# A change to a kernel

A Trainium2 kernel in raw Bass. Each change is traced through the code before it is run; then its result is given, and at the end why.

## The inputs

From the reference program:

~~~python
D_MODEL = 1024
BATCH = 1
SEQ = 512
DEPTH = 2
S5_WIDTH = D_MODEL // 2
S5_GROUP_CH = 16
S5_GROUPS = S5_WIDTH // S5_GROUP_CH
S5_STATE = 64
LRU_WIDTH = D_MODEL // 2
LRU_BLOCKS = 8
LRU_BLOCK_DIM = LRU_WIDTH // LRU_BLOCKS
CONV_WIDTH = 4
RG_C = 8.0
EVEN_IN = S5_WIDTH + 2 * LRU_WIDTH
EVEN_OUT = S5_WIDTH + LRU_WIDTH
MLA_HEADS = 8
Q_LORA = 384
KV_LORA = 256
NOPE_DIM = 128
ROPE_DIM = 64
V_DIM = 128
QK_DIM = NOPE_DIM + ROPE_DIM
MLA_IN = Q_LORA + KV_LORA + ROPE_DIM
ROPE_THETA = 10000.0
Q_BLOCK = 128
N_GROUPS = 8
EXPERTS_PER_GROUP = 8
N_EXPERTS = N_GROUPS * EXPERTS_PER_GROUP
TOP_K = 2
D_EXPERT = 256
MOE_BLOCK = 128
N_EVEN = (DEPTH + 1) // 2
N_ODD = DEPTH // 2
RMS_EPS = 1e-6
NEG_INF = -1e30
kernel_name = "hybrid_s5_rglru_mla_hmoe"
~~~

The reference program's inputs, by name, type and shape:

~~~text
x: float32 [1, 512, 1024]
positions: int32 [1, 512]
ev_norm: float32 [1, 1024]
ev_w_in: float32 [1, 1024, 1536]
s5_lambda_re: float32 [1, 32, 64]
s5_lambda_im: float32 [1, 32, 64]
s5_log_dt: float32 [1, 32]
s5_b_re: float32 [1, 32, 64, 16]
s5_b_im: float32 [1, 32, 64, 16]
s5_c_re: float32 [1, 32, 16, 64]
s5_c_im: float32 [1, 32, 16, 64]
s5_d: float32 [1, 32, 16]
s5_glu_w: float32 [1, 512, 512]
s5_glu_b: float32 [1, 512]
lru_conv_w: float32 [1, 4, 512]
lru_conv_b: float32 [1, 512]
lru_wa: float32 [1, 8, 64, 64]
lru_ba: float32 [1, 512]
lru_wi: float32 [1, 8, 64, 64]
lru_bi: float32 [1, 512]
lru_lambda: float32 [1, 512]
ev_w_out: float32 [1, 1024, 1024]
od_norm: float32 [1, 1024]
mla_w_in: float32 [1, 1024, 704]
mla_cq_norm: float32 [1, 384]
mla_ckv_norm: float32 [1, 256]
mla_w_uq: float32 [1, 384, 1536]
mla_w_ukv: float32 [1, 256, 2048]
mla_q_norm: float32 [1, 192]
mla_k_norm: float32 [1, 192]
mla_w_o: float32 [1, 1024, 1024]
ffn_norm: float32 [2, 1024]
moe_w_group: float32 [2, 1024, 8]
moe_b_group: float32 [2, 8]
moe_w_expert: float32 [2, 1024, 64]
moe_b_expert: float32 [2, 64]
moe_w1: float32 [2, 64, 1024, 256]
moe_w3: float32 [2, 64, 1024, 256]
moe_w2: float32 [2, 64, 256, 1024]
~~~

## The kernel

This version passes the check below. Parts that the changes do not touch are left out, as marked.

~~~python
import math
import concourse.bass as bass
from concourse import mybir
from contextlib import ExitStack
import numpy as np
F32 = mybir.dt.float32
I32 = mybir.dt.int32
ALU = mybir.AluOpType
ACT = mybir.ActivationFunctionType
AX = mybir.AxisListType
P = 128
D = 1024
T = 512
TC = T // P
KC = D // P
# ... lines 16 to 20 left out
H = 8
QL, KVL, NOPE, ROPE, VD = 384, 256, 128, 64, 128
QK = NOPE + ROPE
MLA_IN = QL + KVL + ROPE
ATT_SCALE = 1.0 / math.sqrt(QK)
NG, EG = 8, 8
NE = NG * EG
# ... lines 28 to 30 left out
ROWS = 4 * CAP
# ... lines 32 to 34 left out
NOROW = 8 * T
# ... lines 36 to 51 left out
ORDER = [0, 1, 6] + [b for i in range(4) for b in (2 + i, 7 + 3 * i, 8 + 3 * i, 9 + 3 * i)]
NP = len(ORDER)
NBLK = NP
TIMES = [(p, r) for p, b in enumerate(ORDER) for _, _, r in strips(b)]
WHEN = {r: t for t, (p, r) in enumerate(TIMES)}
PASS_AT = [p for p, r in TIMES]
C_ID, C_UP, C_ONE, C_ID2, C_MASK = 0, 128, 256, 384, 448
C_T, C_I, C_DESC, C_INVF = 576, 1088, 1120, 1128
C_LATE, C_ROW, C_WIDE, C_ID8, C_PIX = 1160, 1224, 1288, 1352, 1360
C_END = 1361
# ... lines 62 to 81 left out
        np.float32(10000.0), np.arange(0, ROPE, 2, dtype=np.float32) / np.float32(ROPE), dtype=np.float32)
    return c
def hybrid_decoder(nc, a, out):
    ctx = ExitStack()
    with ctx:
        def sb(name, shape, dt=F32):
            return ctx.enter_context(nc.sbuf_tensor(name, shape, dt))
        def sem(name):
            return ctx.enter_context(nc.semaphore(name))
        ring = [sb(f"ring{b}", [P, 3, KC * DE]) for b in range(RING)]
        x = sb("x", [P, TC, D])
        rega = sb("region_a", [P, TC * D])
        regb = sb("region_b", [P, KC * T])
        wbuf = sb("wbuf", [P, 2 * KC * 512])
        gain = sb("gain", [P, D])
        con = sb("con", [P, C_END])
        extra = sb("extra", [P, 4096])
        smalls = sb("smalls", [P, 922])
        scr = sb("scr", [P, 2944])
        blkidx = sb("blkidx", [P, NBLK], I32)
        elist = sb("elist", [1, NE], I32)
        ovi = sb("ovi", [1, OVMAX + 2], I32)
        ps = ctx.enter_context(nc.psum_tensor("ps", [P, 8, 512], F32))
# ... lines 105 to 121 left out
        hrow = [nc.dram_tensor(f"hrow{l}", [T, D], F32, kind="Internal").ap() for l in range(2)]
# ... lines 123 to 127 left out
        s_ssq, s_root = sem("s_ssq"), sem("s_root")
# ... lines 129 to 132 left out
        s_v = sem("s_v")
# ... lines 134 to 139 left out
        def vlink(ins):
            chain["v"] += 1
            ins.then_inc(s_v, 1)
            nc.vector.wait_ge(s_v, chain["v"])
        def glink(ins):
            chain["g"] += 1
            ins.then_inc(s_g, 1)
            nc.gpsimd.wait_ge(s_g, chain["g"])
# ... lines 148 to 151 left out
        V, S, G, TE = nc.vector, nc.scalar, nc.gpsimd, nc.tensor
# ... lines 153 to 159 left out
        def norm_sums(n):
            for c in range(TC):
# ... lines 162 to 164 left out
                S.activation(root[:, c:c + 1], ssq[:, c:c + 1], ACT.Sqrt, bias=eps, scale=1.0 / D)\
                    .then_inc(s_root, 1)
        def norm_scalar(n):
            for c in range(TC):
                S.wait_ge(s_tr, TC * n + c + 1)
                S.activation(hT[:, 0:4, c * P:(c + 1) * P],
                             ps[:, nbank(n, c), :].rearrange("p (k t) -> p k t", k=4), ACT.Copy).then_inc(s_eva, 1)
        def norm_rows(n, c):
            V.wait_ge(s_root, TC * n + c + 1)
# ... lines 174 to 421 left out
        def even_scalar():
            S.wait_ge(s_prm, 1)
            S.activation(s5q[1], s5q[2], ACT.Exp).then_inc(s_pra, 1)
            S.activation(mag4, s5q[2], ACT.Exp, scale=float(LC)).then_inc(s_pra, 1)
# ... lines 426 to 443 left out
            for n in range(2 * MT):
                S.wait_ge(s_s5p, UTE + n + 1)
                S.activation(wb[n // MT][:, (n % MT) * T:(n % MT + 1) * T], ps[:, ((4, 0)[n // MT] + n % MT), :],
                             ACT.Copy).then_inc(s_s5e, 1)
# ... lines 448 to 487 left out
        def lru_out(m):
# ... lines 489 to 491 left out
            S.activation(xT[:, m, 3:3 + T], ps[:, 4 + m, :], ACT.Copy).then_inc(s_pje, 1)
        def tt(o, p, q, op):
            vlink(V.tensor_tensor(o, p, q, op))
        def ts(o, p, s1, op1, s2=None, op2=None):
            if s2 is None:
                vlink(V.tensor_scalar(o, p, s1, None, op1))
            else:
                vlink(V.tensor_scalar(o, p, s1, s2, op1, op2))
# ... lines 500 to 541 left out
        def even_vector():
# ... lines 543 to 595 left out
            for dst, (p1, p2, op) in ((bd[0], (pwr, pwi, ALU.subtract)), (bd[1], (pwi, pwr, ALU.add))):
                for i in range(LC):
                    V.tensor_tensor(bt4[0][:, :, i, :], qr, up(p1, LC - 1 - i), ALU.mult)
                    ins = V.tensor_tensor(bt4[1][:, :, i, :], qi_, up(p2, LC - 1 - i), ALU.mult)
# ... lines 600 to 610 left out
            for b, (p1, p2, sign) in enumerate(((pwr, pwi, 1.0), (pwi, pwr, -1.0))):
                V.tensor_tensor(c1, each_power(cre), each_row(p1), ALU.mult)
                tt(c2, each_power(cim), each_row(p2), ALU.mult)
                for g in range(2):
                    r = slice(64 * g, 64 * g + 64)
                    ins = V.scalar_tensor_tensor(wc[b][r, :, :, 16 * g:16 * g + 16], c1[r, :, :, :], sign, c2[r, :, :, :],
# ... lines 617 to 619 left out
            def conv(m):
# ... lines 621 to 624 left out
                for j in range(3):
                    ins = V.scalar_tensor_tensor(xfT[m], xT[:, m, j:j + T], convw[j][:, m:m + 1], xfT[m],
# ... lines 627 to 683 left out
        def even_gpsimd():
# ... lines 685 to 687 left out
            G.nop().then_inc(s_xpad, 1)
            for b in range(2):
                glink(G.memset(wc[b].rearrange("p s j n -> p (s j n)"), 0.0))
            G.nop().then_inc(s_xpad, 1)
            G.dma_start(lruw, a["p_gate_w"]).then_inc(s_lw, 16)
            G.wait_ge(s_brd, 1)
            G.tensor_copy(b0[0], bd[0][:, :, LC - 1, :])
            glink(G.tensor_copy(b0[1], bd[1][:, :, LC - 1, :]))
            G.nop().then_inc(s_wc, 1)
            G.wait_ge(s_prm, 2)
            glink(G.memset(toep, 0.0))
            G.nop().then_inc(s_wc, 1)
            G.wait_ge(s_pj, MT)
            glink(G.tensor_copy(by_group(dec), mag4[:, :, None].to_broadcast([P, NS5, NC])))
            glink(G.memset(by_group(dec)[:, :, 0:1], 0.0))
            G.nop().then_inc(s_wc, 1)
            G.wait_ge(s_con, 16)
            G.wait_ge(s_par, 16 * NPAR)
            glink(G.tensor_tensor(eye32, id2[:, 0:32], id2[:, 32:64], ALU.add))
            dg = ct5[1].rearrange("p s j h -> p (s j h)")[:, 0:512].rearrange("p (s n) -> p s n", s=NS5)
            glink(G.tensor_tensor(dg, eye32[:, None, :].to_broadcast([P, NS5, 32]),
                                  dskip[:, :, None].to_broadcast([P, NS5, 32]), ALU.mult))
            G.wait_ge(s_te, 4 * LC)
            for i in range(LC):
                r = slice(32 * i, 32 * i + 32)
                ins = G.tensor_tensor(toep[r, :, 32 * i:32 * i + 32], toep[r, :, 32 * i:32 * i + 32], dg[r, :, :], ALU.add)
            glink(ins)
            G.nop().then_inc(s_wc, 1)
            for m in range(MT):
                G.wait_ge(s_lr, m + 1)
                G.wait_ge(s_pje, MT + m + 1)
                G.tensor_tensor(gT[:, m, :], iT[:, m, :], gT[:, m, :], ALU.mult).then_inc(s_yb, 1)
        HW = MLA_IN // 2
        win = [v.rearrange("p (k n) -> p k n", k=KC) for v in (r2[:, 0:KC * HW], wbuf[:, 4608:4608 + KC * HW])]
        wuq = wbuf[:, 0:3 * H * QK].rearrange("p (k n) -> p k n", k=3)
        wukv = regb[:, :].rearrange("p (k n) -> p k n", k=2)
        vbuf = rega[:, :].rearrange("p (c n) -> p c n", c=TC)
# ... lines 725 to 730 left out
        rows = [r1[:, 2560:6144], r3[:, 0:3584]]
        qif = [r[:, 0:H * QK] for r in rows]
        kif = [r[:, 1536:1536 + H * NOPE] for r in rows]
        qi = [r.rearrange("p (h d) -> p h d", h=H) for r in qif]
        ki = [r.rearrange("p (h d) -> p h d", h=H) for r in kif]
        rp = [r[:, 2560:3584].rearrange("p (h d) -> p h d", h=2 * H) for r in rows]
        sq = extra[:, 0:1536]
        cbuf = extra[:, 1536:1536 + MLA_IN]
        pr = [r3[:, 4096 + i * 512:4608 + i * 512] for i in range(4)] + [sq[:, i * 512:(i + 1) * 512] for i in range(2)]
        pT = [extra[:, 2240 + i * 512:2752 + i * 512] for i in range(3)] + [sq[:, 1024:1536]]
        SBANK = (0, 1, 2, 7)
        kro = extra[:, 3776:4032].rearrange("p (c d) -> p c d", c=TC)
        half = ROPE // 2
        rt = [cbuf[:, i * 256:(i + 1) * 256].rearrange("p (h d) -> p h d", h=H) for i in range(2)]
        scl, nscl = extra[:, 4032:4064], extra[:, 4064:4096]
# ... lines 746 to 753 left out
        css, croot, crs = small(2), small(2), small(2)
        hss, hroot, hrs, krss = small(16), small(16), small(16), small(1)
# ... lines 756 to 762 stand in the diff
        s_ct = sem("s_ct")
        s_cte = sem("s_cte")
# ... lines 765 to 787 left out
        def copied(u):
            return s_qa, u + 1
# ... lines 790 to 796 stand in the diff
                                         start=k == 0, stop=k == KC - 1)
                last.then_inc(s_c, 1)
                if c:
                    odd_ctrans(c - 1)
# ... lines 801 to 806 stand in the diff
                if u in (4, 6):
                    TE.wait_ge(s_cte, u // 2 + 1)
# ... lines 809 to 812 left out
                if kind == "q":
                    for k in range(3):
                        last = TE.matmul(bank, cT[:, k, cc], wuq[:, k, n * 512:(n + 1) * 512],
# ... lines 816 to 878 left out
        def odd_scalar():
# ... lines 880 to 903 left out
            for u, (kind, c, n) in enumerate(UNITS):
                bank = ps[:, UBANK[u % 8], :]
                S.wait_ge(s_q, u + 1)
                if kind == "q":
                    if c >= 2 and n == 0:
                        S.wait_ge(s_q, unit("t", c - 2, 5) + 1)
                    S.activation(qif[c % 2][:, n * 512:(n + 1) * 512], bank, ACT.Copy).then_inc(s_qa, 1)
# ... lines 911 to 933 left out
                if n < 2:
                    S.activation(qTn[:, 4 * n:4 * n + 4, cc], src, ACT.Copy, scale=gnq).then_inc(s_qa, 1)
                elif n in (3, 4):
                    S.activation(kTn[:, 4 * (n - 3):4 * (n - 3) + 4, cc], src, ACT.Copy, scale=gnk).then_inc(s_qa, 1)
                else:
                    S.activation((qTr, kTr)[n // 3][:, :, cc], src, ACT.Copy).then_inc(s_qa, 1)
                if n == 1 and c + 1 < TC:
                    keys_root(c + 1)
            for n in range(H * TC + 4):
# ... lines 943 to 950 left out
                if m >= 0:
# ... lines 952 to 955 left out
                    S.activation(pT[m % 4][:, 0:nk], ps[:, 3 + m % 2, 0:nk], ACT.Copy).then_inc(s_pte, 1)
        def odd_vector():
# ... lines 958 to 993 left out
            for c in range(TC):
# ... lines 995 to 1006 left out
                def turn(t):
                    return t[:, c:c + 1, :].to_broadcast([P, H, half])
                t1, t2 = q_[:, :, NOPE:NOPE + half], q_[:, :, NOPE + half:QK]
                f1, f2 = p_[:, 0:8, 0:half], p_[:, 0:8, half:ROPE]
                V.tensor_tensor(rt[0], t2, turn(qss), ALU.mult)
                V.tensor_tensor(rt[1], t1, turn(qcs), ALU.mult)
                V.tensor_tensor(f1, t1, turn(qcc), ALU.mult)
                tt(f2, t2, turn(qsc), ALU.mult)
# ... lines 1015 to 1017 left out
                vlink(V.reduce_sum(hss[:, 8:16], sq[:, 0:H * NOPE].rearrange("p (h d) -> p h d", h=H), AX.X))
# ... lines 1019 to 1023 left out
                vlink(V.reciprocal(hrs, hroot))
# ... lines 1025 to 1030 left out
            for n in range(H * TC + 7):
                if n < H * TC:
# ... lines 1033 to 1037 left out
                    vlink(V.reduce_max(mx[:, b:b + 1], bank[:, 0:nk], AX.X))
# ... lines 1039 to 1042 left out
                if 0 <= m < H * TC:
                    b = m % 3
                    V.wait_ge(s_ex, m + 1)
                    vlink(V.reciprocal(ri[:, b:b + 1], rs[:, b:b + 1]))
# ... lines 1047 to 1059 left out
        R, R2 = scr[:, 0:1024], scr[:, 1024:2048]
        t8e = R2[:, 192:224].rearrange("p (c g) -> p c g", c=TC)
        s8 = R2[:, 224:256].rearrange("p (c g) -> p c g", c=TC)
        j8 = R2[:, 256:320].rearrange("p (j c e) -> p j c e", j=2, c=TC)
        u8 = R2[:, 320:352].rearrange("p (c e) -> p c e", c=TC)
        oh = R2[:, 352:384].rearrange("p (c g) -> p c g", c=TC)
        t8 = R2[:, 384:416].rearrange("p (c g) -> p c g", c=TC)
        eg = R2[:, 416:448].rearrange("p (c g) -> p c g", c=TC)
        o1 = R2[:, 448:480].rearrange("p (c g) -> p c g", c=TC)
        o2 = R2[:, 480:512].rearrange("p (c g) -> p c g", c=TC)
        o12 = R2[:, 448:512].rearrange("p (j c e) -> p j c e", j=2, c=TC)
# ... lines 1071 to 1077 stand in the diff
        tokf, gatef = scr[:, 2368:2368 + NBLK], scr[:, 2400:2400 + NBLK]
        hid = scr[:, 2432:2432 + DE]
        hidT = scr[:, 2688:2688 + FC * ROWS].rearrange("p (f s) -> p f s", f=FC)
        ovw = R2[0:1, :].rearrange("p (i e) -> p i e", i=16)
        gmx, v1, v2, pg, g12, tm, vd = small(4), small(4), small(4), small(4), small(8), small(4), small(4)
# ... lines 1083 to 1087 left out
        xtr = regb[:, 0:KC * ROWS].rearrange("p (k s) -> p k s", k=KC)
        xin = [regb[:, 1024:2048], R]
        back = regb[:, 2048:2560].rearrange("p (c t) -> p c t", c=TC)
        yo = regb[:, 3072:4096]
# ... lines 1092 to 1098 stand in the diff
        xxtr = R[:, 512:1024].rearrange("p (k s) -> p k s", k=KC)
        xback = R2[0:XR, 0:512].rearrange("p (c t) -> p c t", c=TC)
        xtmp = R2[:, 512:768].rearrange("p (c s) -> p c s", c=TC)
        xtmp2 = R2[:, 768:1024].rearrange("p (c s) -> p c s", c=TC)
        xhid = R2[0:XR, 512:768]
# ... lines 1104 to 1115 stand in the diff
        s_lg = sem("s_lg")
        s_gu = sem("s_gu")
# ... lines 1118 to 1120 left out
        s_hst = sem("s_hst")
        s_oh0, s_fr, s_fre = sem("s_oh0"), sem("s_fr"), sem("s_fre")
        s_hot, s_tab, s_dst = sem("s_hot"), sem("s_tab"), sem("s_dst")
        s_ec, s_er, s_el = sem("s_ec"), sem("s_er"), sem("s_el")
        s_xi = [sem(f"s_xi{j}") for j in range(2)]
        s_xtp, s_xte = sem("s_xtp"), sem("s_xte")
        s_up, s_si, s_ac = sem("s_up"), sem("s_si"), sem("s_ac")
        s_ht, s_hte = sem("s_ht"), sem("s_hte")
        s_sel = sem("s_sel")
        s_dn, s_ye = sem("s_dn"), sem("s_ye")
        s_cb, s_ca = sem("s_cb"), sem("s_ca")
# ... lines 1132 to 1138 stand in the diff
            for _ in range(n):
                TE.matmul(ps[:, 7, :], ident, tcount, start=True, stop=True)
        def route_tensor(l):
# ... lines 1142 to 1161 left out
            keep_clock(5)
            TE.wait_ge(s_rt, l + 1)
            rk = ps[:, 4, 0:TC * NE]
            TE.matmul(rk, tri, mm[:, :, :], start=True, stop=False)
            for b in range(TC - 1):
                last = TE.matmul(rk[:, (b + 1) * NE:TC * NE], ones, mm[:, b:b + 1, :].to_broadcast([P, TC - 1 - b, NE]),
                                 start=False, stop=b == TC - 2)
            last.then_inc(s_rc, 1)
# ... lines 1170 to 1190 stand in the diff
            tt(t8, t8, con[:, C_DESC:C_DESC + 8][:, None, :].to_broadcast([P, TC, 8]), ALU.mult)
            vlink(V.reduce_max(tm, t8, AX.X))
            tt(oneh, t8, tm[:, :, None].to_broadcast([P, TC, 8]), ALU.is_equal)
        def of_choice(out, src):
            ohb = oh[:, :, :, None].to_broadcast([P, TC, NG, EG])
            tt(wk[:, :, :].rearrange("p c (g e) -> p c g e", g=NG), src, ohb, ALU.mult)
            vlink(V.reduce_sum(u8, wk[:, :, :].rearrange("p c (g e) -> p c e g", g=NG), AX.X))
            tt(j8, o12, u8[:, None, :, :].to_broadcast([P, 2, TC, EG]), ALU.mult)
            vlink(V.reduce_sum(out, j8.rearrange("p j c e -> p (j c) e"), AX.X))
        def by_expert(v):
            return v.rearrange("p (g e) -> p g e", g=NG)[:, None, :, :].to_broadcast([P, TC, NG, EG])
        def route_vector(l):
# ... lines 1203 to 1210 left out
            vlink(V.reduce_sum(eg, w4.rearrange("p c g e -> p c e g"), AX.X))
# ... lines 1212 to 1216 left out
               s8[:, :, None, :].to_broadcast([P, TC, NG, EG]), ALU.mult)
            V.nop().then_inc(s_rt, 1)
# ... lines 1219 to 1225 stand in the diff
            for c in range(TC):
                for e in range(2):
                    ins = V.tensor_scalar(oh0[:, c, 64 * e:64 * (e + 1)], tcount[:, 0:64], rk01[:, c, e:e + 1],
                                          mm[:, c, e:e + 1], ALU.is_equal, ALU.mult)
                ins.then_inc(s_oh0, 1)
            of_choice(rk8, rk.rearrange("p c (g e) -> p c g e", g=NG))
# ... lines 1232 to 1241 stand in the diff
            vlink(V.tensor_tensor_scan(e2, ones[:, 0:NE], e1, 0.0, ALU.mult, ALU.add))
            ts(hn, e2[:, NE - 1:NE], -(STATIC - 1.0), ALU.add)
            stt(e3, e2, 2.0, tcount[:, 0:NE], ALU.mult, ALU.subtract)
            stt(e3, e3, hn, e1, ALU.subtract, ALU.mult)
            stt(e1, e2, e2[:, NE - 1:NE], late, ALU.subtract, ALU.mult)
            tt(e3, e3, e1, ALU.subtract)
            tt(turn_of, e3, tcount[:, 0:NE], ALU.add)
            stt(wide, turn_of, STATIC + HEAVY - 0.5, two, ALU.is_lt, ALU.mult)
            ts(e1, turn_of, float(STATIC + HEAVY), ALU.min, 32.0, ALU.mult)
            stt(e1, turn_of, 32.0, e1, ALU.mult, ALU.add)
            ts(e2, turn_of, STATIC + HEAVY - 0.5, ALU.is_gt, 64.0, ALU.mult)
            tt(e1, e1, e2, ALU.add)
            tt(e1, e1, row, ALU.add)
# ... lines 1255 to 1260 stand in the diff
            stt(dest8, wide8, -8192.0, code8, ALU.mult, ALU.add)
            tt(dest8, dest8, rk8, ALU.add)
            tt(dest8, dest8, far8, ALU.add)
            ts(blk8, dest8, 1.0 / ROWS, ALU.mult, -(ROWS - 1) / (2.0 * ROWS), ALU.add)
            ts(blk8, blk8, ROUND, ALU.add)
            ts(blk8, blk8, -ROUND, ALU.add)
# ... lines 1267 to 1273 stand in the diff
            V.wait_ge(s_re, 2 * l + 2)
            vlink(V.reduce_sum(pg, t8e, AX.X))
            vlink(V.reciprocal(pg, pg))
            ts(v2, v1, 1.0, ALU.add)
# ... lines 1278 to 1297 stand in the diff
            if q:
                V.wait_ge(s_cb, 8 * n)
            V.tensor_scalar(back.rearrange("p c t -> p (c t)"), tcount, tokf[:, b:b + 1], gatef[:, b:b + 1],
                            ALU.is_equal, ALU.mult).then_inc(s_sel, 1)
        def extra_places(l):
# ... lines 1303 to 1307 left out
            vlink(V.tensor_tensor_scan(ovs, ones[:, 0:NE], ovb, 0.0, ALU.mult, ALU.add))
            tt(ovb, ovs, ovb, ALU.subtract)
            of_choice(ov8, by_expert(ovb))
            stt(ov8, ov8, float(CAP), over8, ALU.mult, ALU.add)
            stt(ovd, ov8, -float(CAP), far8, ALU.add, ALU.add)
            ts(ovd, ovd, -FAR, ALU.add)
        def extra_counts(l):
            for i in range(2):
                tt(ovw[:, :, :], ovs[0:1, None, :].to_broadcast([1, 16, NE]),
                   con[0:1, C_I + 16 * i:C_I + 16 * (i + 1)][:, :, None].to_broadcast([1, 16, NE]), ALU.is_le)
                vlink(V.reduce_sum(ovf[0:1, 16 * i:16 * (i + 1)], ovw[:, :, :], AX.X))
            ts(ovf[0:1, 0:32], ovf[0:1, 0:32], float(NE - 1), ALU.min)
            ts(ovf[0:1, 32:33], ovs[0:1, NE - 1:NE], 0.5, ALU.mult, 0.25, ALU.add)
            ts(ovf[0:1, 32:33], ovf[0:1, 32:33], ROUND, ALU.add)
            ts(ovf[0:1, 32:33], ovf[0:1, 32:33], -ROUND, ALU.add)
            vlink(V.tensor_copy(ovi[0:1, :], ovf[0:1, :]))
            V.nop().then_inc(s_ov, 1)
        def route_scalar(l):
# ... lines 1326 to 1333 stand in the diff
            return xin[j].rearrange("p (q k) -> p k q", k=KC)[:, k, :]
        def up_weights(b, k):
            return w13[b].rearrange("p a (k f) -> p k a f", k=KC)[:, k, :, :]
# ... lines 1337 to 1339 left out
        def gather(n):
            l, q = n // NP, n % NP
            if q > 1:
                G.wait_ge(s_xtp, 2 * (n - 1))
            b = ORDER[q]
# ... lines 1345 to 1350 stand in the diff
                gather(NP * l + q)
        def te_rows(n):
            l, q = n // NP, n % NP
            if q:
# ... lines 1355 to 1375 stand in the diff
            TE.wait_ge(s_ac, n + 1)
            if n:
# ... lines 1378 to 1381 left out
        def te_down(n):
            l, q = n // NP, n % NP
            TE.wait_ge(s_hte, n + 1)
            for r, t in strip_slots(q):
                TE.wait_ge(s_w2[t % SLOTS], 16 * turn(l, t))
            if n:
                TE.wait_ge(s_ca, 8 * n)
            for nh in range(2):
                for f in range(FC):
                    at = f * D + nh * 512
                    for r, t in strip_slots(q):
                        last = TE.matmul(ps[r, 6 + nh, :], hidT[:, f, r], w2[t % SLOTS][:, at:at + 512],
                                         start=f == 0, stop=f == FC - 1)
                last.then_inc(s_dn, 1)
        def te_combine(n):
            TE.wait_ge(s_ye, 2 * n + 2)
            TE.wait_ge(s_sel, n + 1)
            for i in range(8):
                if 8 * n + i > 3:
                    TE.wait_ge(s_ca, 8 * n + i - 3)
                TE.matmul(ps[:, SUMS[i % 4], :], back[:, i // 2, :], yo[:, (i % 2) * 512:(i % 2 + 1) * 512],
# ... lines 1403 to 1424 stand in the diff
                S.activation(xtr[:, 4:8, :].rearrange("p k s -> p (k s)"), ps[:, 1, :], ACT.Copy).then_inc(s_xte, 1)
            def gate(n):
                S.wait_ge(s_up, n + 1)
# ... lines 1428 to 1430 left out
            def yout(n):
# ... lines 1432 to 1434 left out
                S.activation(yo[:, 512:1024], ps[:, 7, :], ACT.Copy).then_inc(s_ye, 1)
            rows(NP * l)
# ... lines 1437 to 1445 stand in the diff
            V.wait_ge(s_cb, 8 * n + i + 1)
            xs = x[:, i // 2, (i % 2) * 512:(i % 2 + 1) * 512]
            V.tensor_tensor(xs, ps[:, SUMS[i % 4], :], xs, ALU.add).then_inc(s_ca, 1)
        def moe_vector(l):
            def rows(n):
                V.wait_ge(s_xtp, 2 * n + 1)
                if n:
                    V.wait_ge(s_up, n)
                V.tensor_copy(xtr[:, 0:4, :].rearrange("p k s -> p (k s)"), ps[:, 0, :]).then_inc(s_xte, 1)
# ... lines 1455 to 1467 left out
            def all_added(n):
                if n:
                    V.wait_ge(s_ca, 8 * n)
                for c in range(TC):
                    added(n, 2 * c)
# ... lines 1473 to 1492 stand in the diff
                    extra_counts(l)
                if q >= NP - 2:
                    all_added(n)
                if q == NP - 2:
# ... lines 1497 to 1501 left out
        def up_weights_load(b, w, e, s):
            for n, name in enumerate(("moe_w1", "moe_w3")):
                src = a[name][w][bass.ds(e, 1), :, :].rearrange("a (p k) f -> p (a k f)", k=KC)
                nc.sync.dma_start(w13[b][:, n, :], src).then_inc(s, 16)
        def down_weights_load(b, w, e, s):
# ... lines 1507 to 1513 stand in the diff
            SP = nc.sync
            SP.wait_ge(s_el, l + 1)
            for q in range(NP):
                todo = []
                for t in range(STATIC, NE):
                    if PASS_AT[t] == q:
                        r = TIMES[t][1]
# ... lines 1521 to 1528 stand in the diff
        OG, OT, OX, OUP, OSI, OAC, OHT, OHE, ODN, OYE = range(1, 11)
        STEPS = 18
        OVPAIR = (OVMAX + 1) // 2
        def overflow(eng, l):
            eng.wait_ge(s_ov, l + 1)
            return eng.value_load(ovi[0:1, 32:33], min_val=0, max_val=OVPAIR)
        def extra_blocks(eng, l, nov, body):
            n = NP * l + NP - 2
            with eng.If(0 < nov):
# ... lines 1538 to 1543 stand in the diff
        def extra_tensor(l, nov):
            st = s_ostep[l]
            def body(i):
# ... lines 1547 to 1557 left out
                TE.wait_ge(s_ow[l], 96 * (i + 1))
                TE.sem_inc(s_gate4, 1)
# ... lines 1560 to 1566 stand in the diff
                TE.sem_inc(s_gate4, 1)
                for f in range(FC):
# ... lines 1569 to 1572 left out
                for nh in range(2):
                    for f in range(FC):
                        for g in range(2):
                            r = slice(CAP * g, CAP * (g + 1))
                            at = f * D + nh * 512
                            last = TE.matmul(ps[r, 6 + nh, :], xhidT[:, f, r], w2[4 + g][:, at:at + 512],
                                             start=f == 0, stop=f == FC - 1)
                last.then_inc(st, 1)
                for c in range(TC):
                    TE.wait_ge(st, STEPS * i + OYE + 2 * c)
                    TE.sem_inc(s_gate4, 1)
                    for nh in range(2):
                        last = TE.matmul(ps[:, 6 + nh, :], xback[:, c, :], xyo[:, nh * 512:(nh + 1) * 512],
# ... lines 1586 to 1596 left out
        def extra_vector(l, nov):
            st = s_ostep[l]
            def body(i):
# ... lines 1600 to 1604 left out
                xlink(l, V.tensor_tensor(xhotg, xhot, each(g12, 0), ALU.mult), i, 2)
                xlink(l, V.tensor_tensor(xtmp2, xtmp, each(g12, 1), ALU.mult), i, 3)
                xlink(l, V.tensor_tensor(xhotg, xhotg, xtmp2, ALU.add), i, 4)
                xlink(l, V.tensor_tensor(xhot, xhot, xtmp, ALU.add), i, 5)
                xlink(l, V.tensor_scalar(ovd, ovd, -float(XR), None, ALU.add), i, 6)
                V.nop().then_inc(st, 1)
                V.wait_ge(st, STEPS * i + OT)
                for b in range(2):
                    V.tensor_copy(xxtr[:, 4 * b:4 * b + 4, :],
# ... lines 1614 to 1630 left out
        def extra_sync(l):
            SP = nc.sync
# ... lines 1633 to 1643 stand in the diff
        NPAR = 2
        block = ctx.enter_context(nc.Block())
        @block.sync
        def _(sp):
            for c in range(TC):
                sp.dma_start(x[:, c, :], a["x"][c * P:(c + 1) * P, :]).then_inc(s_x[c], 16)
                if c == 0:
                    sp.dma_start(con[:, 0:P], a["p_const"][:, 0:P]).then_inc(s_id, 16)
            wv = a["ev_w_in"].rearrange("(p k) n -> p k n", k=KC)
            sp.dma_start(wcol[0], wv[:, :, 0:512]).then_inc(s_ev_x[0], 16)
            sp.dma_start(con[:, P:C_END], a["p_const"][:, P:C_END]).then_inc(s_con, 16)
            sp.dma_start(wcol[1], wv[:, :, 512:1024]).then_inc(s_ev_x[1], 16)
            sp.wait_ge(s_s5p, LC)
            sp.dma_start(wcol[0], wv[:, :, 1024:1536]).then_inc(s_ev_x[2], 16)
            wo = a["ev_w_out"].rearrange("(k p) n -> p k n", p=P)
            sp.wait_ge(s_pj, 2 * MT)
            sp.dma_start(glu, a["p_glu_w"]).then_inc(s_gw, 16)
            sp.wait_ge(s_cy, MT)
            for n in range(2):
                sp.dma_start(wout0[n], wo[:, :, n * 512:(n + 1) * 512]).then_inc(s_wb[n], 16)
            sp.wait_ge(s_yb, MT)
# ... lines 1665 to 1668 left out
            sp.wait_ge(s_op, 8)
# ... lines 1670 to 1672 left out
            down_load(0, 5)
            moe_sync(0)
# ... lines 1675 to 1684 stand in the diff
            wo = a["mla_w_o"].rearrange("(k p) n -> p k n", p=P)
            for n in range(2):
                sp.dma_start(wout[n], wo[:, :, n * 512:(n + 1) * 512]).then_inc(s_wb[n], 16)
            sp.wait_ge(s_sc, H * TC)
# ... lines 1689 to 1693 left out
            sp.wait_ge(s_op, 9)
            up_load(1, 5)
            sp.wait_ge(s_op, 16)
# ... lines 1697 to 1701 left out
            sp.wait_ge(s_out, 16 * TC)
# ... lines 1703 to 1737 left out
        def _(act):
# ... lines 1739 to 1746 left out
            for l in range(2):
                norm_scalar(1 + 2 * l)
                for c in range(TC):
                    act.wait_ge(s_h, TC * (2 * l + 1) + c + 1)
                    act.dma_start(hrow[l][c * P:(c + 1) * P, :], h[:, c, :]).then_inc(s_hst, 16)
                route_scalar(l)
                moe_scalar(l)
                if l:
                    for c in range(TC):
                        act.wait_ge(s_ca, 8 * (2 * NP - 1) + 2 * c + 2)
# ... lines 1757 to 1839 left out
~~~

## The check

Each version is built for the chip and then run in the instruction-level simulator with its race detector on. The run must end, and the outputs must be finite and agree with the reference within bounds. A version can fail by a data race, a semaphore race, a deadlock, NaN or inf, wrong values, a read of memory that it has not written, or a refusal by the build. The simulator fills memory that was never written with NaN and refuses most reads of bytes that still belong to an earlier tile.

## Change 1, to the kernel above

~~~diff
--- before.py
+++ after.py
@@ -756,7 +756,7 @@
         mx, nb, rs, ri = small(3), small(3), small(3), small(3)
         s_pos = sem("s_pos")
         s_ang, s_rsn = sem("s_ang"), sem("s_rsn")
-        s_win, s_ukv = sem("s_win"), sem("s_ukv")
+        s_win, s_wuq, s_ukv = sem("s_win"), sem("s_wuq"), sem("s_ukv")
         s_c = sem("s_c")
         s_cr = sem("s_cr")
         s_cn = sem("s_cn")
@@ -790,7 +790,7 @@
         def odd_tensor():
             for c in range(TC):
                 if c == 0:
-                    TE.wait_ge(s_win, 48)
+                    TE.wait_ge(s_win, 32)
                 for n in range(2):
                     for k in range(KC):
                         last = TE.matmul(ps[:, 4 * n + c, 0:HW], hT[:, k, c * P:(c + 1) * P], win[n][:, k, :],
@@ -801,6 +801,7 @@
             for u, (kind, c, n) in enumerate(UNITS):
                 if u == 0:
                     TE.wait_ge(s_cte, 2)
+                    TE.wait_ge(s_wuq, 16)
                 if u == 3:
                     odd_ctrans(TC - 1)
                     TE.wait_ge(s_ukv, 16)
@@ -1071,7 +1072,7 @@
         e1, e2, e3 = R2[:, 0:64], R2[:, 64:128], R2[:, 128:192]
         mm = R2[:, 512:768].rearrange("p (c e) -> p c e", c=TC)
         wk = R2[:, 768:1024].rearrange("p (c e) -> p c e", c=TC)
-        eqt = R2[0:NE, 768:768 + NE]
+        eqt = scr[0:NE, 2432:2432 + NE]
         ovb, ovs = scr[:, 2048:2112], scr[:, 2112:2176]
         turn_of, wide = scr[:, 2176:2240], scr[:, 2240:2304]
         cnts = scr[:, 2304:2368]
@@ -1092,7 +1093,7 @@
         hot_s = regb[:, 2048:3072].rearrange("p (j s) -> p j s", j=8)
         oh0 = regb[:, 3072:3584].rearrange("p (c s) -> p c s", c=TC)
         hot_b = regb[:, 3584:3584 + 8 * NBLK].rearrange("p (j b) -> p j b", j=8)
-        hot_v = [regb[:, 3744 + 160 * i:3744 + 160 * i + 8 * NBLK].rearrange("p (j b) -> p j b", j=8) for i in range(2)]
+        hot_v = regb[:, 3744:3744 + 16 * NBLK].rearrange("p (j i b) -> p j i b", j=8, i=2)
         XR = 2 * CAP
         xhot = R[:, 0:TC * XR].rearrange("p (c s) -> p c s", c=TC)
         xhotg = R[:, 256:256 + TC * XR].rearrange("p (c s) -> p c s", c=TC)
@@ -1104,12 +1105,19 @@
         xhidT = R2[:, 768:768 + FC * XR].rearrange("p (f s) -> p f s", f=FC)
         xyo = regb[0:XR, 3072:4096]
         w13 = [ring[b][:, 0:2, :] for b in range(RING)]
-        w13 += [v.rearrange("p (a n) -> p a n", a=2) for v in (wbuf[:, 0:4096], extra[:, :])]
+        w13 += [v.rearrange("p (a n) -> p a n", a=2) for v in (wbuf[:, 0:4096], extra[:, :], rega[:, :])]
         w2 = [ring[b][:, 2, :] for b in range(RING)] + [wbuf[:, 4096:6144], wbuf[:, 6144:8192]]
         SLOTS = len(w2)
         TURNS = [len(range(b, NE, SLOTS)) for b in range(SLOTS)]
+        UP_LAST = 56
+        UP_SLOT = [t % 7 if t < UP_LAST else (t - UP_LAST) % 6 for t in range(NE)]
+        UP_TURNS = [UP_SLOT.count(b) for b in range(7)]
         def turn(l, t):
             return TURNS[t % SLOTS] * l + t // SLOTS + 1
+        def up_turn(l, t):
+            return UP_TURNS[UP_SLOT[t]] * l + UP_SLOT[:t + 1].count(UP_SLOT[t])
+        def up_before(t):
+            return max(u for u in range(t) if UP_SLOT[u] == UP_SLOT[t])
         def strip_slots(q):
             return [(slice(at, at + n), WHEN[r]) for at, n, r in strips(ORDER[q])]
         s_rw = sem("s_rw")
@@ -1132,7 +1140,8 @@
         s_ov = sem("s_ov")
         s_ow = [sem(f"s_ow{l}") for l in range(2)]
         s_ostep = [sem(f"s_ostep{l}") for l in range(2)]
-        s_w13 = [sem(f"s_w13{b}") for b in range(SLOTS)]
+        s_w13 = [sem(f"s_w13{b}") for b in range(SLOTS + 1)]
+        s_hb = [sem(f"s_hb{l}") for l in range(2)]
         s_w2 = [sem(f"s_w2{b}") for b in range(SLOTS)]
         s_gate, s_gate4 = sem("s_gate"), sem("s_gate4")
         def keep_clock(n):
@@ -1170,21 +1179,19 @@
             for b in range(TC):
                 last = TE.matmul(ps[:, 5, 0:NE], ones, mm[:, b, :], start=b == 0, stop=b == TC - 1)
             last.then_inc(s_rc, 1)
-            keep_clock(1)
-            for c in range(TC):
-                TE.wait_ge(s_oh0, TC * l + c + 1)
-                for nh in range(2):
+            for nh in range(2):
+                for c in range(TC):
+                    TE.wait_ge(s_oh0, TC * l + c + 1)
                     last = TE.matmul(ps[:, 2 + nh, :], oh0[:, c, :], h[:, c, nh * 512:(nh + 1) * 512],
                                      start=c == 0, stop=c == TC - 1)
-            last.then_inc(s_fr, 1)
-        def places_tensor(l):
-            for i in range(2):
-                TE.wait_ge(s_hot, 2 * l + i + 1)
-                for j in range(8):
-                    last = TE.matmul(ps[:, 6 - i, 0:NBLK], hot_s[:, j, :], hot_v[i][:, j, :], start=j == 0, stop=j == 7)
-                last.then_inc(s_tab, 1)
+                last.then_inc(s_fr, 1)
             TE.wait_ge(s_ec, l + 1)
             TE.matmul(ps[0:1, 7, 0:NE], ecol[0:NE, :], ident[0:NE, 0:NE], start=True, stop=True).then_inc(s_er, 1)
+        def places_tensor(l):
+            TE.wait_ge(s_hot, l + 1)
+            for j in range(8):
+                last = TE.matmul(ps[:, 3, 0:2 * NBLK], hot_s[:, j, :], hot_v[:, j, :, :], start=j == 0, stop=j == 7)
+            last.then_inc(s_tab, 1)
         def first_max(oneh, val, best):
             vlink(V.reduce_max(best, val, AX.X))
             tt(t8, val, best[:, :, None].to_broadcast([P, TC, 8]), ALU.is_equal)
@@ -1219,7 +1226,6 @@
             tt(t8, gl, gmx[:, :, None].to_broadcast([P, TC, 8]), ALU.subtract)
             tt(vd, v2, v1, ALU.subtract)
             V.nop().then_inc(s_gu, 1)
-            vlink(V.memset(xin[1], 0.0))
             rk = ps[:, 4, 0:TC * NE].rearrange("p (c e) -> p c e", c=TC)
             V.wait_ge(s_rc, 2 * l + 1)
             vlink(V.tensor_copy(rk01, rk[:, :, 0:2]))
@@ -1232,10 +1238,8 @@
             V.wait_ge(s_rc, 2 * l + 2)
             vlink(V.tensor_copy(cnts, ps[:, 5, 0:NE]))
             turns(l)
+            expert_list(l)
             places(l)
-            gates(l)
-            gated_places(l)
-            expert_list(l)
         def turns(l):
             late, row, two = (con[:, i:i + NE] for i in (C_LATE, C_ROW, C_WIDE))
             stt(e1, cnts, CAP + 0.5, late, ALU.is_gt, ALU.mult)
@@ -1255,6 +1259,9 @@
             stt(e1, wide, 8192.0, e1, ALU.mult, ALU.add)
         def places(l):
             of_choice(code8, by_expert(e1))
+            V.wait_ge(s_er, l + 1)
+            V.tensor_copy(elist[:, :], ps[0:1, 7, 0:NE]).then_inc(s_el, 1)
+            gates(l)
             ts(wide8, code8, 8191.5, ALU.is_gt)
             stt(over8, wide8, -float(CAP), rk8, ALU.mult, ALU.add)
             ts(far8, over8, CAP - 0.5, ALU.is_gt, FAR, ALU.mult)
@@ -1267,7 +1274,8 @@
             stt(dest8, blk8, -float(ROWS), dest8, ALU.mult, ALU.add)
             tt(hot_b, tcount[:, None, 0:NBLK].to_broadcast([P, 8, NBLK]),
                blk8[:, :, None].to_broadcast([P, 8, NBLK]), ALU.is_equal)
-            tt(hot_v[0], hot_b, con[:, C_ID8:C_ID8 + 8][:, :, None].to_broadcast([P, 8, NBLK]), ALU.mult)
+            tt(hot_v[:, :, 0, :], hot_b, con[:, C_ID8:C_ID8 + 8][:, :, None].to_broadcast([P, 8, NBLK]), ALU.mult)
+            tt(hot_v[:, :, 1, :], hot_b, g12[:, :, None].to_broadcast([P, 8, NBLK]), ALU.mult)
             V.tensor_tensor(hot_s, tcount[:, None, 0:ROWS].to_broadcast([P, 8, ROWS]),
                             dest8[:, :, None].to_broadcast([P, 8, ROWS]), ALU.is_equal).then_inc(s_hot, 1)
         def gates(l):
@@ -1278,20 +1286,16 @@
             vlink(V.reciprocal(v2, v2))
             tt(g12[:, 0:4], pg, v2, ALU.mult)
             tt(g12[:, 4:8], g12[:, 0:4], v1, ALU.mult)
-        def gated_places(l):
-            V.tensor_tensor(hot_v[1], hot_b, g12[:, :, None].to_broadcast([P, 8, NBLK]), ALU.mult).then_inc(s_hot, 1)
         def expert_list(l):
             ts(eqt, turn_of[0:NE, :], con[0:NE, C_PIX:C_PIX + 1], ALU.is_equal)
             tt(eqt, eqt, tcount[0:NE, 0:NE], ALU.mult)
             V.reduce_sum(ecol[0:NE, :], eqt, AX.X).then_inc(s_ec, 1)
+        def index_vector(l):
+            V.wait_ge(s_tab, l + 1)
+            V.tensor_scalar(blkidx[:, :], ps[:, 3, 0:NBLK], float(NOROW), None, ALU.add).then_inc(s_dst, 1)
         def tables_vector(l):
-            V.wait_ge(s_tab, 2 * l + 1)
-            V.tensor_scalar(blkidx[:, :], ps[:, 6, 0:NBLK], float(NOROW), None, ALU.add).then_inc(s_dst, 1)
-            ts(tokf, ps[:, 6, 0:NBLK], float(NOROW), ALU.add)
-            V.wait_ge(s_tab, 2 * l + 2)
-            vlink(V.tensor_copy(gatef, ps[:, 5, 0:NBLK]))
-            V.wait_ge(s_er, l + 1)
-            V.tensor_copy(elist[:, :], ps[0:1, 7, 0:NE]).then_inc(s_el, 1)
+            ts(tokf, ps[:, 3, 0:NBLK], float(NOROW), ALU.add)
+            vlink(V.tensor_copy(gatef, ps[:, 3, NBLK:2 * NBLK]))
         def pick(n):
             q = n % NP
             b = ORDER[q]
@@ -1326,8 +1330,9 @@
             S.wait_ge(s_gu, l + 1)
             S.activation(t8e, t8, ACT.Exp).then_inc(s_re, 1)
             S.activation(v1, vd, ACT.Exp).then_inc(s_re, 1)
-            S.wait_ge(s_fr, l + 1)
-            S.activation(xin[0], ps[:, 2:4, :].rearrange("p b n -> p (b n)"), ACT.Copy).then_inc(s_fre, 1)
+            for nh in range(2):
+                S.wait_ge(s_fr, 2 * l + nh + 1)
+                S.activation(xin[0][:, nh * 512:(nh + 1) * 512], ps[:, 2 + nh, :], ACT.Copy).then_inc(s_fre, 1)
         def h_block(c, k):
             return h[:, c, :].rearrange("p (q k) -> p k q", k=KC)[:, k, :]
         def xin_block(j, k):
@@ -1345,6 +1350,8 @@
             G.indirect_dma_start(xin[q % 2], None, hrow[l], bass.IndirectOffsetOnAxis(ap=blkidx[:, b:b + 1], axis=0),
                                  bounds_check=T - 1, oob_is_err=False).then_inc(s_xi[q % 2], 16)
         def moe_gpsimd(l):
+            G.wait_ge(s_root, TC * (2 * l + 2))
+            glink(G.memset(xin[1], 0.0))
             G.wait_ge(s_hst, 64 * l + 64)
             G.wait_ge(s_dst, l + 1)
             for q in range(1, NP):
@@ -1355,21 +1362,23 @@
                 TE.wait_ge(s_xi[q % 2], 16 * (NP // 2 * l + (q + 1) // 2))
                 TE.wait_ge(s_xte, 2 * n)
             else:
-                TE.wait_ge(s_fre, l + 1)
+                TE.wait_ge(s_fre, 2 * l + 2)
             for k in range(KC):
                 last = TE.transpose(ps[:, k // 4, (k % 4) * ROWS:(k % 4 + 1) * ROWS], xin_block(q % 2, k), ident)
                 if k % 4 == 3:
                     last.then_inc(s_xtp, 1)
         def te_up(n):
             l, q = n // NP, n % NP
-            TE.wait_ge(s_xte, 2 * n + 2)
+            TE.wait_ge(s_xte, 2 * n + (2 if q else 1))
             for r, t in strip_slots(q):
-                TE.wait_ge(s_w13[t % SLOTS], 32 * turn(l, t))
+                TE.wait_ge(s_w13[UP_SLOT[t]], 32 * up_turn(l, t))
             if q:
                 TE.wait_ge(s_ac, n)
             for k in range(KC):
+                if k == 4:
+                    TE.wait_ge(s_xte, 2 * n + 2)
                 for r, t in strip_slots(q):
-                    last = TE.matmul(ps[r, 2, :], xtr[:, k, r], up_weights(t % SLOTS, k),
+                    last = TE.matmul(ps[r, 2, :], xtr[:, k, r], up_weights(UP_SLOT[t], k),
                                      start=k == 0, stop=k == KC - 1)
             last.then_inc(s_up, 1)
         def te_hidden(n):
@@ -1403,22 +1412,30 @@
                           start=True, stop=True).then_inc(s_cb, 1)
         def moe_tensor(l):
             te_rows(NP * l)
-            places_tensor(l)
             for q in range(NP):
                 n = NP * l + q
                 te_up(n)
+                if q == 0:
+                    places_tensor(l)
                 if 0 < q < NP - 1:
                     te_combine(n - 1)
-                if q < NP - 1:
+                if 0 < q < NP - 1:
                     te_rows(n + 1)
                 te_hidden(n)
                 te_down(n)
+                if q == 0:
+                    te_rows(n + 1)
                 if q >= NP - 2:
                     te_combine(n)
                 if q == NP - 2:
                     extra_tensor(l, overflow(TE, l))
         def moe_scalar(l):
             def rows(n):
+                if n % NP == 0:
+                    S.wait_ge(s_xtp, 2 * n + 1)
+                    if n:
+                        S.wait_ge(s_up, n)
+                    S.activation(xtr[:, 0:4, :].rearrange("p k s -> p (k s)"), ps[:, 0, :], ACT.Copy).then_inc(s_xte, 1)
                 S.wait_ge(s_xtp, 2 * n + 2)
                 if n:
                     S.wait_ge(s_up, n)
@@ -1437,9 +1454,11 @@
             for q in range(NP):
                 n = NP * l + q
                 gate(n)
-                if q < NP - 1:
+                if 0 < q < NP - 1:
                     rows(n + 1)
                 yout(n)
+                if q == 0:
+                    rows(n + 1)
                 if q == NP - 2:
                     extra_scalar(l, overflow(S, l))
         def added(n, i):
@@ -1473,20 +1492,21 @@
                     added(n, 2 * c + 1)
                     if n == NP - 1 and c:
                         norm_rows(2, c - 1)
-            rows(NP * l)
-            tables_vector(l)
-            pick(NP * l)
             for q in range(NP):
                 n = NP * l + q
                 gated(n)
+                if q == 0:
+                    index_vector(l)
                 if 0 < q < NP - 1:
                     all_added(n - 1)
-                if q < NP - 1:
                     rows(n + 1)
                 hidden(n)
+                if q == 0:
+                    tables_vector(l)
                 yout(n)
-                if 0 < q:
-                    pick(n)
+                if q == 0:
+                    rows(n + 1)
+                pick(n)
                 if q == 0:
                     extra_places(l)
                 if q == 1:
@@ -1507,7 +1527,7 @@
             src = a["moe_w2"][w][bass.ds(e, 1), :, :].rearrange("a (p k) f -> p (a k f)", k=FC)
             nc.sync.dma_start(w2[b], src).then_inc(s, 16)
         def up_load(l, e):
-            up_weights_load(e % SLOTS, l, e, s_w13[e % SLOTS])
+            up_weights_load(UP_SLOT[e], l, e, s_w13[UP_SLOT[e]])
         def down_load(l, e):
             down_weights_load(e % SLOTS, l, e, s_w2[e % SLOTS])
         def moe_sync(l):
@@ -1521,8 +1541,12 @@
                         e = SP.value_load(elist[0:1, r:r + 1], min_val=0, max_val=NE - 1)
                         todo.append((t, e))
                 for t, e in todo:
-                    SP.wait_ge(s_up, NP * l + PASS_AT[t - SLOTS] + 1)
-                    up_weights_load(t % SLOTS, l, e, s_w13[t % SLOTS])
+                    if t == 6:
+                        SP.wait_ge(s_fr, 2 * l + 2)
+                        SP.wait_ge(s_hst, 64 * l + 64)
+                    else:
+                        SP.wait_ge(s_up, NP * l + PASS_AT[up_before(t)] + 1)
+                    up_weights_load(UP_SLOT[t], l, e, s_w13[UP_SLOT[t]])
                 for t, e in todo:
                     SP.wait_ge(s_dn, 2 * (NP * l + PASS_AT[t - SLOTS]) + 2)
                     down_weights_load(t % SLOTS, l, e, s_w2[t % SLOTS])
@@ -1538,6 +1562,7 @@
                 if eng is TE:
                     eng.wait_ge(s_xte, 2 * n + 4)
                     eng.wait_ge(s_ca, 8 * n + 8)
+                    eng.wait_ge(s_hb[l], 16)
                 with eng.Fori(0, OVPAIR) as i:
                     with eng.If(i < nov):
                         body(i)
@@ -1560,7 +1585,7 @@
                 for k in range(KC):
                     for g in range(2):
                         r = slice(CAP * g, CAP * (g + 1))
-                        last = TE.matmul(ps[r, 2, :], xxtr[:, k, r], up_weights(4 + g, k),
+                        last = TE.matmul(ps[r, 2, :], xxtr[:, k, r], up_weights(2 + g, k),
                                          start=k == 0, stop=k == KC - 1)
                 last.then_inc(st, 1)
                 TE.wait_ge(st, STEPS * i + OAC)
@@ -1633,11 +1658,12 @@
             nov = overflow(SP, l)
             with SP.If(0 < nov):
                 SP.wait_ge(s_dn, 2 * (NP * l + NP - 2) + 2)
+                SP.dma_start(h, hrow[l].rearrange("(c p) d -> p c d", p=P)).then_inc(s_hb[l], 16)
                 with SP.Fori(0, OVPAIR) as i:
                     with SP.If(i < nov):
                         for g in range(2):
                             e = SP.value_load(ovi[0:1, bass.ds(2 * i + g, 1)], min_val=0, max_val=NE - 1)
-                            up_weights_load(4 + g, l, e, s_ow[l])
+                            up_weights_load(2 + g, l, e, s_ow[l])
                             down_weights_load(4 + g, l, e, s_ow[l])
                         SP.wait_ge(s_ostep[l], STEPS * (i + 1))
                         SP.sem_inc(s_gate, 1)
@@ -1675,10 +1701,10 @@
             extra_sync(0)
             wv = a["mla_w_in"].rearrange("(p k) n -> p k n", k=KC)
             sp.wait_ge(s_dn, 2 * (NP - 1))
-            sp.dma_start(wuq, a["mla_w_uq"].rearrange("(k p) n -> p k n", p=P)).then_inc(s_win, 16)
+            sp.dma_start(win[0], wv[:, :, 0:HW]).then_inc(s_win, 16)
             sp.dma_start(win[1], wv[:, :, HW:2 * HW]).then_inc(s_win, 16)
             sp.wait_ge(s_up, NP)
-            sp.dma_start(win[0], wv[:, :, 0:HW]).then_inc(s_win, 16)
+            sp.dma_start(wuq, a["mla_w_uq"].rearrange("(k p) n -> p k n", p=P)).then_inc(s_wuq, 16)
             sp.wait_ge(s_c, TC)
             sp.dma_start(wukv, a["mla_w_ukv"].rearrange("(k p) n -> p k n", p=P)).then_inc(s_ukv, 16)
             sp.wait_ge(s_q, unit("kv", TC - 1, 3) + 1)
~~~

### Trace

1. Hunks in order.
- New `s_wuq`; the `s_win` wait goes 48 to 32; `s_wuq` is waited at u == 0.
- `eqt` moves to scr 2432:2496.
- `hot_v` becomes one `[p j i b]` view.
- `w13` gains slot 6 (`rega`), with `UP_SLOT`, `up_turn`, `up_before`, and semaphores `s_w13[6]` and `s_hb`.
- The first-block matmuls run nh-outer, with two `s_fr` increments.
- The `ecol` matmul (bank 7) moves earlier. `places_tensor` makes one group in bank 3.
- V reorders the expert list, gates and tables.
- The memset of `xin[1]` moves to G.
- S does both halves of pass 0's `xtr`.
- Pass 0's next rows come after down.
- SP load waits change; `h` is reloaded before overflow; overflow uses up slots 2 and 3; the MLA loads swap.

2. Sizes. `hot_v` spans 3744 + 16*19 = 4048, inside regb's 4096; `hot_b` ends at 3736. The rhs `hot_v[:, j, :, :]` is 2x19 = 38 columns, and the output `ps[:, 3, 0:38]` is 38. Slot 6 views `rega[:, :]`, 4096 columns, as 2x2048, the shape of the other slots. Legal.

3. Slot arithmetic. `ORDER` has 3 + 16 = 19 passes. `strips` is left out. 64 strips on 19 blocks fit two strips in blocks 0 to 5 and four in the rest: pass 0 holds t 0,1; pass 1 2,3; pass 2 4..7; pass 3 8,9; pass 16 52..55; pass 17 56..59; pass 18 60..63. `UP_SLOT`: t=6 is 6, t=7 is 0, t=55 is 6, 56..61 are 0..5, 62 is 0, 63 is 1. Slot 6 has 8 turns per layer (6, 13, ..., 55). `up_turn(1,6)` = 8+1 = 9, so the wait is 288, reached by the ninth load pair. Static 0..5 keep slots 0..5.

4. Does SP overwrite a slot still being read? t=7 waits for pass 0. t=9 (slot 2, before t=2) waits for pass 1. t=31 (slot 3, before t=24) waits for pass 8. t=60 follows 53 in pass 16. t=62 follows 56 in pass 17, so the wait is `s_up` 18. Each load from t=7 on waits for an earlier pass than the one it feeds, so there is no cycle. The `w2` slots and their waits are unchanged.

5. Slot 6 on top of `h`. Taking `h` as the `rega` view, its late readers are the first-block matmuls and the row stores. t=6 waits `s_fr, 2 * l + 2`, which covers both nh groups, and `s_hst, 64 * l + 64`, all four stores. The full count is needed for DMA completion, and it is waited. Earlier transposes precede on PE, and V's writes of `h` come before `s_h`. Closed.

6. Overflow reads `h` again. SP waits `s_dn` for pass 17, so slot 6's last reader in pass 16 is done. It reloads from `hrow[l]`, whose stores it already waited for, and TE waits `s_hb[l], 16` inside the same positive-`nov` branch. Up slots 2 and 3 were last read by t=58,59 in pass 17; pass 18 uses 4,5,0,1. `w2[4]` and `w2[5]` were last read in pass 17. TE's matmul now names `2 + g`, as the loader does. V's later `norm_rows(2, ...)` write to `h` follows the overflow steps.

7. MLA loads. `win[0]` is r2 0:2816; with r2 as ring 2, pass 18 reads only its down part from 4096. `s_dn >= 36` covers passes 0..17, and `extra_sync(0)` has waited its last step. `win[1]` covers wbuf 4608:7424, the `w2` slots 4 and 5, also free. `wuq` covers wbuf 0:4608, where t=60 reads slot 4 in pass 18, and it waits `s_up, NP`. TE needs 32 on `s_win` before the first projection and `s_wuq` 16 before u=0. Closed.

8. Route order. TE: counts, two groups each waiting `s_oh0`, then `s_ec`, then the bank 7 row. V: oh0, of_choice, counts, turns, `expert_list` (`s_ec`), of_choice, wait `s_er`. Every producer precedes its wait, so nothing cycles. The unlinked `reduce_sum(ecol, eqt)` would have met `wk`'s next write at the old address; `eqt` now lies in `hid`, which of_choice does not touch. `hid` is next written by gating, after `s_er`. Bank 7 is next written by `te_down(0)`, behind V's gating and the elist copy.

9. Gates. `gates(l)` waits `s_re, 2 * l + 2`; `t8e` at R2 192:224 is untouched by `j8`, `u8`, `oh` or `wk`. `g12` is written before the `hot_v[:, :, 1, :]` product, and both `tt` calls link before `s_hot`.

10. First block. S reads bank 2 after the first `s_fr` while TE writes bank 3: separate banks. `te_rows` waits `s_fre` 2l+2. S alone writes `xtr` halves in order; `te_up` waits 2n+1, then 2n+2 at k=4. For n=19, S waits `s_up` 19.

11. Bank 3. `places_tensor` writes after `te_rows`, whose `s_fre` wait ended S's read of bank 3. V reads it in `index_vector` and, after `hidden(0)`, in `tables_vector`. Does `te_hidden(0)` write bank 3 in between? It waits only `s_ac`, which V raises before `index_vector`. The bank of the hidden transposes, and `SUMS`, are left out. `te_up` uses 2 and `te_down` 6 and 7. `te_combine(0)` comes after `s_sel` and `s_ye`, so after the table reads. Only the unseen hidden bank could break this.

12. regb overlaps. `yo` (3072:4096) covers `hot_v`, and `back` covers the first half of `hot_s`. `yout(0)` follows `te_down(0)`, which PE completes after `places_tensor`; `pick(0)` follows on V. Closed.

13. Pass 0 and 1 progress. V: gated(0), index (`s_dst`), hidden, tables, yout, rows(1), pick(0). G gathers after `s_dst`; TE does `te_rows(1)` after `te_down(0)`; S does yout then rows(1). Pass 1: `te_up(1)`, `te_combine(0)` with `s_sel` 1, `te_rows(2)`; V adds, does rows(2), and `pick(1)` waits `s_cb` 8. At q=17 `pick` precedes `all_added(n)`. At q=18 `pick` waits `s_cb` 144, already produced. No deadlock.

14. G's memset of R. It waits `s_root` 8 or 16, the end of norm 1 or 3's sums, and `glink` orders it before the gather. Whether the norm rows or the router weights use R is left out. Printed routing temporaries in scr lie in R2 or from 2048 of scr.

15. Forecast. No printed line yields a fault. The riskiest new access is V's bank 3 read across `te_hidden(0)`; its start is closed by `TE.wait_ge(s_fre, 2 * l + 2)`, its end rests on an unseen bank. The `rega` slot is closed by the `s_fr` and `s_hst` waits. A pass is expected; if it fails, a race on bank 3 or R comes first.

Verdict before the run: it passes the check (chance of passing: 74 in 100).

### Result

The version passed the check. It also gave the right result on a Trainium2 chip.

## Why change 1 passed

A near version failed with a data race:

~~~text
RaceCondition: Single-core race (core 0)
WRITE(scr) without proper synchronization with prior op READ(scr) which is DVE instruction #255, but this WRITE is only synchronized with DVE instructions through #254.
Prior Instruction I-4309 : DVE TensorReduce wait:S[s_v]>=166 out=[dt.float32@smalls_set+888:[[922, 64], [1, 1]]] in=[dt.float32@scr_set+1792:[[2944, 64], [1, 64]]] op=AluOpType.add axis=AxisListType.X  update:S[s_ec]++1
Current Instruction I-4310 : DVE TensorTensor out=[dt.float32@scr_set+1792:[[2944, 128], [1, 256]]] in=[dt.float32@scr_set+1024:[[2944, 128], [0, 4], [1, 64]], dt.float32@scr_set+1376:[[2944, 128], [1, 32], [0, 8]]] op=AluOpType.mult  update:S[s_v]++1
~~~

From that version to this one:

~~~diff
--- before.py
+++ after.py
@@ -757,5 +757,5 @@
         s_pos = sem("s_pos")
         s_ang, s_rsn = sem("s_ang"), sem("s_rsn")
-        s_win, s_ukv = sem("s_win"), sem("s_ukv")
+        s_win, s_wuq, s_ukv = sem("s_win"), sem("s_wuq"), sem("s_ukv")
         s_c = sem("s_c")
         s_cr = sem("s_cr")
@@ -791,5 +791,5 @@
             for c in range(TC):
                 if c == 0:
-                    TE.wait_ge(s_win, 48)
+                    TE.wait_ge(s_win, 32)
                 for n in range(2):
                     for k in range(KC):
@@ -802,4 +802,5 @@
                 if u == 0:
                     TE.wait_ge(s_cte, 2)
+                    TE.wait_ge(s_wuq, 16)
                 if u == 3:
                     odd_ctrans(TC - 1)
@@ -1072,5 +1073,5 @@
         mm = R2[:, 512:768].rearrange("p (c e) -> p c e", c=TC)
         wk = R2[:, 768:1024].rearrange("p (c e) -> p c e", c=TC)
-        eqt = R2[0:NE, 768:768 + NE]
+        eqt = scr[0:NE, 2432:2432 + NE]
         ovb, ovs = scr[:, 2048:2112], scr[:, 2112:2176]
         turn_of, wide = scr[:, 2176:2240], scr[:, 2240:2304]
@@ -1704,5 +1705,5 @@
             sp.dma_start(win[1], wv[:, :, HW:2 * HW]).then_inc(s_win, 16)
             sp.wait_ge(s_up, NP)
-            sp.dma_start(wuq, a["mla_w_uq"].rearrange("(k p) n -> p k n", p=P)).then_inc(s_win, 16)
+            sp.dma_start(wuq, a["mla_w_uq"].rearrange("(k p) n -> p k n", p=P)).then_inc(s_wuq, 16)
             sp.wait_ge(s_c, TC)
             sp.dma_start(wukv, a["mla_w_ukv"].rearrange("(k p) n -> p k n", p=P)).then_inc(s_ukv, 16)
~~~

The easiest place to break is the end of `expert_list`, which this change moves directly in front of `places`. Its last instruction, `V.reduce_sum(ecol[0:NE, :], eqt, AX.X).then_inc(s_ec, 1)`, is not passed to `vlink`, so Vector does not wait for it. The next instruction is the first product of `of_choice(code8, by_expert(e1))`, which writes `wk`.

In the near version `eqt` was `R2[0:NE, 768:768 + NE]`, which is scr 1792:1856, inside `wk` at scr 1792:2048. The message names that pair: I-4309 reads scr+1792 and raises `s_ec`; I-4310 writes scr+1792 from scr+1024 (`e1`) and scr+1376 (`oh`), synchronized only through #254. The rule comes from the message: a later Vector write over a read needs proper synchronization with that read, even on one engine. The Trainium skill measures unsynchronized same-engine read-after-write only; this write-after-read was not run on a chip.

Here `eqt = scr[0:NE, 2432:2432 + NE]` lies in `hid`, which `of_choice` does not write. `V.wait_ge(s_er, l + 1)` then covers the reduce through `s_ec` and the `ecol` matmul, before Vector reaches `gated(0)`. The lines that write `hid` in the gating are left out; the gating on Scalar starts only after `s_up`, which Tensor raises behind the same `ecol` matmul. The other lines that differ from the near version give the `wuq` load its own semaphore; they touch neither instruction in the message. In the starting kernel the old address was safe because `expert_list` ran last and the same `s_er` wait came before the next write of `wk`.

The trace in hindsight. The forecast was right. Step 8 decided it: it names the unlinked `reduce_sum(ecol, eqt)`, the `wk` write at the old address and the later `s_er` wait, exactly the pair in the message. The recounted values include the pass table, the slot 6 wait of 288, `s_dn` 36 and `hot_v` ending at 4048. Steps 11 and 14 rested on left-out lines: the bank of the hidden transposes, and which norm and router buffers use R. The clean simulator run settles both doubts for the checker; the chip run shows only a right result. Step 3 inferred the strip counts without the left-out `strips`, and step 5 took `h` as a view of `rega`.

To carry over. When a Vector block ending in an unlinked instruction is moved in front of another, compare the byte range it reads with the first writes of the new neighbour, and find the wait that covers the read before those bytes are reused.
